# A change to a kernel

A Trainium2 kernel in Tile. Each change is traced through the code before it is run; then its result is given, and at the end why.

## The inputs

From the reference program:

~~~python
D_MODEL = 1024
BATCH = 1
SEQ = 256
DEPTH = 1
GRID_W = 64
CTX_LEN = 256
HEAD_DIM = 64
KV_HEADS = 2
A_HEADS = 8
B_HEADS = 8
GROUP = A_HEADS // KV_HEADS
Q_BLOCK = 128
WINDOW = 128
BAND = Q_BLOCK + 2 * WINDOW
ROPE_HALF = HEAD_DIM // 2
ROPE_THETA = 10000.0
N_EXPERTS = 32
TOP_K = 4
D_EXPERT = D_MODEL
SWIGLU_ALPHA = 1.702
SWIGLU_LIMIT = 7.0
RMS_EPS = 1e-6
ATTN_SCALE = HEAD_DIM ** -0.5
NEG_INF = -1e30
KV_W = KV_HEADS * HEAD_DIM
Q_A = A_HEADS * HEAD_DIM
Q_B = B_HEADS * HEAD_DIM
KV_COLS = 4 * KV_W
IN_COLS = KV_COLS + Q_A + Q_B + 2 * D_MODEL
kernel_name = 'hybrid_gated_gqa_window_moe_dit_block'
_drawn_inputs = setup_inputs
def setup_inputs(seed: int = 0) -> dict:
    key = jax.random.key(seed)
    ks = jax.random.split(key, 22)
    L, D = DEPTH, D_MODEL
    def nrm(k, shape, scale):
        return jax.random.normal(k, shape, jnp.float32) * scale
    return {
        'x': nrm(ks[0], (BATCH, SEQ, D), 1.0),
        'c': nrm(ks[1], (BATCH, D), 1.0),
        'ctx': nrm(ks[2], (BATCH, CTX_LEN, D), 1.0),
        'c_ctx': nrm(ks[3], (D,), 1.0),
        'w_mod': nrm(ks[4], (L, D, 6 * D), 0.5 * D ** -0.5),
        'b_mod': nrm(ks[5], (L, 6 * D), 0.01),
        'norm1_g': 1.0 + nrm(ks[6], (L, D), 0.02),
        'norm2_g': 1.0 + nrm(ks[7], (L, D), 0.02),
        'w_in': nrm(ks[8], (L, D, IN_COLS), D ** -0.5),
        'q_norm_g': 1.0 + nrm(ks[9], (L, HEAD_DIM), 0.02),
        'k_norm_g': 1.0 + nrm(ks[10], (L, HEAD_DIM), 0.02),
        'sink': nrm(ks[11], (L, B_HEADS), 0.5),
        'w_br_a': nrm(ks[12], (L, Q_A, D), Q_A ** -0.5),
        'w_br_b': nrm(ks[13], (L, Q_B, D), Q_B ** -0.5),
        'w_o': nrm(ks[14], (L, D, D), D ** -0.5),
        'w_router': nrm(ks[15], (L, D, N_EXPERTS), D ** -0.5),
        'b_router': nrm(ks[16], (L, N_EXPERTS), 0.01),
        'w_e1': nrm(ks[17], (L, N_EXPERTS, D, 2 * D_EXPERT), D ** -0.5),
        'b_e1': nrm(ks[18], (L, N_EXPERTS, 2 * D_EXPERT), 0.01),
        'w_e2': nrm(ks[19], (L, N_EXPERTS, D_EXPERT, D), D_EXPERT ** -0.5),
        'b_e2': nrm(ks[20], (L, N_EXPERTS, D), 0.01),
        'final_g': 1.0 + nrm(ks[21], (D,), 0.02),
    }
def setup_inputs(seed=0):
    import zlib
    import numpy as np
    out = dict(_drawn_inputs(seed))
    spreads = {}
    factors = {'ctx': 2.775,
     'b_mod': 3.109,
     'norm1_g': 8.0,
     'norm2_g': 3.688,
     'q_norm_g': 8.0,
     'k_norm_g': 8.0,
     'sink': 8.0,
     'b_router': 4.85,
     'b_e1': 23.485,
     'b_e2': 64.0,
     'final_g': 7.346}
    for name, (base, spread) in spreads.items():
        noise = np.random.default_rng([zlib.crc32(name.encode()), seed]).standard_normal(out[name].shape)
        drawn = base * np.exp(spread * noise) if base else spread * noise
        out[name] = __import__('jax').numpy.asarray(drawn.astype(out[name].dtype))
    for name, factor in factors.items():
        out[name] = (out[name] * factor).astype(out[name].dtype)
    return out
~~~

## The kernel

This version passes the check below. Parts that the changes do not touch are left out, as marked.

~~~python
from contextlib import ExitStack
import concourse.bass as bass
import concourse.tile as tile
from concourse import mybir
from concourse._compat import with_exitstack
F32 = mybir.dt.float32
F32R = mybir.dt.float32r
BF16 = mybir.dt.bfloat16
I32 = mybir.dt.int32
AF = mybir.ActivationFunctionType
ALU = mybir.AluOpType
AX = mybir.AxisListType
# ... lines 13 to 21 left out
N_RING_A = 5
N_RING_B = 8
C_ID, C_IOTA, C_BD, C_BD2, C_TRI, C_COS, C_SIN, C_MK, C_END = 0, 128, 192, 320, 834, 322, 578, 962, 1218
C_KEEP = 192
V_CC, V_N1G, V_N2G, V_QG, V_BM, V_END = 0, 16, 24, 32, 36, 84
@with_exitstack
def tile_dit_block(ctx: ExitStack, tc: tile.TileContext, xcT, consts, small, rows,
                   w_mod, w_in, w_br, w_o, w_r, w1, b1, w2, b2, out):
    nc = tc.nc
    ctx.enter_context(tc.manual_schedule())
    per = ctx.enter_context(tc.tile_pool(name="per", bufs=1))
    ring_a = ctx.enter_context(tc.tile_pool(name="ring_a", bufs=N_RING_A))
    dram = ctx.enter_context(tc.tile_pool(name="dram", bufs=1, space=DRAM))
    late = ExitStack()
    pieces = []
    for i in range(8):
        pieces.append(("mod0", i, w_mod[i]))
    def ins(*ids):
        pieces.extend(("in", i, w_in[i]) for i in ids)
    def mods(*ids):
        pieces.extend(("mod", i, w_mod[8 + i]) for i in ids)
    ins(2, 6, 3, 7), mods(0), ins(4, 8), mods(1), ins(5, 9, 0, 1), mods(2), ins(10), mods(3), ins(11)
    mods(4, 5), ins(12)
    mods(6, 7, 8), ins(13), mods(9, 10, 11, 12)
    pieces.append(("br", 0, w_br[0]))
    mods(13)
    pieces.append(("br", 1, w_br[1]))
    mods(14, 15)
    for i in range(2, 4):
        pieces.append(("br", i, w_br[i]))
    for i in range(4):
        pieces.append(("wo", i, w_o[i]))
    def w1s(e, ks):
        pieces.extend(("w1", (e, k), w1[e, k]) for k in ks)
    def w2s(e):
        pieces.extend(("w2", (e, k), w2[e, k]) for k in range(4))
    w1s(0, range(8))
    for e in range(NE - 2):
        w1s(e + 1, range(2))
        w2s(e)
        w1s(e + 1, range(2, 8))
# ... lines 63 to 82 stand in the diff
    def take(kind, idx):
        return held[kind, idx][0]
    def done(kind, idx):
# ... lines 86 to 109 stand in the diff
    keep = per.tile([128, C_KEEP], F32, name="keep")
    nc.sync.dma_start(out=keep, in_=consts[:, 0:C_KEEP])
    ident, iota = keep[:, C_ID:C_ID + 128], keep[:, C_IOTA:C_IOTA + 64]
    tanh = [per.tile([128, 4, 256], F32, name=f"tanh{i}", tag="t4", bufs=4) for i in range(4)]
    tmk = tanh[2].rearrange("p a b -> p (a b)")[:, 0:C_END - C_TRI]
    sinkb = f1.tile([128, 8], F32, name="sinkb")
    def const(c, n):
        return cst[:, c - C_KEEP:c - C_KEEP + n]
    bd, bd2 = const(C_BD, 128), const(C_BD2, 2)
    cos, sin = const(C_COS, 256), const(C_SIN, 256)
    ones = per.tile([128, 128], F32, name="ones")
    nc.vector.memset(ones, 1.0)
    ones_b = per.tile([128, 128], BF16, name="ones_b")
    nc.vector.memset(ones_b, 1.0)
    eps = per.tile([128, 1], F32, name="eps")
    nc.vector.memset(eps, EPS)
    tri = per.tile([128, 128], BF16, name="tri")
    id_b = f1.tile([128, 128], BF16, name="id_b")
    mk_b = f1.tile([128, 2, 128], BF16, name="mk_b")
    junk = per.tile([128, 1], F32, name="junk")
    cc = sm[:, V_CC:V_CC + 16].rearrange("p (k r) -> p k r", r=2)
    th = f1.tile([128, 8, 2], F32, name="th")
    nc.scalar.activation(out=th, in_=cc, func=AF.Tanh, scale=0.5)
    cmod = f1.tile([128, 8, 32], F32, name="cmod", tag="t1", bufs=5)
    nc.vector.memset(cmod, 0.0)
    nc.vector.scalar_tensor_tensor(out=th, in0=th, scalar=1.0, in1=cc, op0=ALU.add, op1=ALU.mult)
    nc.vector.tensor_scalar(out=cmod[:, :, 0:2], in0=th, scalar1=0.5, scalar2=None, op0=ALU.mult)
    ssp = ps1.tile([128, 512], F32, name="ssp", tag="y")
    for k in range(8):
        sq = f1.tile([128, 256], F32, name="sq", tag="t1", bufs=5)
        v = xn[0][:, k, :]
# ... lines 141 to 145 left out
    def inv_norm(ps):
        r = f1.tile([128, 256], F32, name="rinv", tag="t1", bufs=5)
        nc.scalar.activation(out=r, in_=ps, func=AF.Sqrt, bias=eps, scale=1.0 / 1024)
# ... lines 149 to 151 left out
    for k in range(8):
        v = xn[0][:, k, :]
        (nc.gpsimd if k >= 6 else nc.vector).tensor_tensor(out=v, in0=v, in1=rinv, op=ALU.mult)
    mod_ps = ps1.tile([128, 512], F32, name="mod", tag="tp", bufs=3)
    for k in range(8):
# ... lines 157 to 161 left out
        if k == 3:
            nc.sync.dma_start(out=cst, in_=consts[:, C_KEEP:C_TRI])
            nc.sync.dma_start(out=tmk, in_=consts[:, C_TRI:C_END])
            nc.sync.dma_start(out=sinkb, in_=rows[0:1, 0:8].to_broadcast([128, 8]))
        if k == 4:
            nc.sync.dma_start(out=xn[1], in_=xcT[1])
            for h in range(2):
# ... lines 169 to 172 left out
                nc.scalar.copy(out=crow[:, 512 * h:512 * h + 512], in_=cps)
    msb = per.tile([128, 512], F32, name="msb", tag="msb")
    nc.vector.tensor_copy(msb, mod_ps)
    mtp = ps1.tile([128, 4, 128], F32, name="mtp", tag="tp", bufs=3)
    for b in range(4):
        nc.tensor.transpose(mtp[:, b, :], msb[:, 128 * b:128 * b + 128], ident)
    mod0 = f1.tile([128, 2, 16], F32, name="mod0")
# ... lines 180 to 184 left out
    moda = per.tile([128, 32], F32, name="moda")
# ... lines 186 to 190 left out
    def mod_end(t):
        mod_left[t // 2] -= 1
        while mod_first[0] < 16 and not mod_left[mod_first[0]]:
# ... lines 194 to 200 left out
    def mod_p():
        t, w = mod_start()
        nc.gpsimd.tensor_tensor(out=w, in0=w, in1=crow, op=ALU.mult)
        mod_sum.append((t, w))
# ... lines 205 to 208 left out
    a1 = f1.tile([128, 2, 8], F32, name="a1")
# ... lines 210 to 212 left out
    h_hi = [hx_hi, f1.tile([128, 8, 256], F32R, name="hc_hi", tag="hc", bufs=2)]
    h_lo = [hx_lo, f1.tile([128, 8, 256], F32R, name="hc_lo", tag="hc", bufs=2)]
    def modulate(r, ks):
        for k in ks:
            v = xn[r][:, k, :]
            if r == 0:
# ... lines 219 to 222 left out
                nc.vector.tensor_tensor(out=h_lo[r][:, k, :], in0=v, in1=h_hi[r][:, k, :].bitcast(F32),
                                        op=ALU.subtract)
            else:
# ... lines 226 to 228 left out
                lo_pend.append(k)
    lo_pend = []
    def modulate_lo():
        while lo_pend:
            k = lo_pend.pop(0)
            nc.vector.scalar_tensor_tensor(out=h_lo[1][:, k, :], in0=xn[1][:, k, :], scalar=mod0[:, 1, k:k + 1],
                                           in1=h_hi[1][:, k, :].bitcast(F32), op0=ALU.add, op1=ALU.subtract)
    n_split = [0]
    def split(src, share):
        n = n_split[0]
        n_split[0] += 1
        hl = per.tile([128, 2048], F32R, name="whl", tag="whl", bufs=3)
        hi, lo = hl[:, 0:1024], hl[:, 1024:2048]
        nc.scalar.copy(out=hi, in_=src)
        (nc.vector if n % share == share - 1 else nc.gpsimd).tensor_tensor(out=lo, in0=src, in1=hi.bitcast(F32),
                                                               op=ALU.subtract)
        return hi, lo
    def mm3(ps, lt, rt, start, stop):
        nc.tensor.matmul(ps, lt[0], rt[0], start=start, stop=False)
        nc.tensor.matmul(ps, lt[0], rt[1], start=False, stop=False)
        nc.tensor.matmul(ps, lt[1], rt[0], start=False, stop=stop)
# ... lines 250 to 252 left out
    halves += [("br", i, b) for i, b in br_order] + [("wo", i, b) for i in range(4) for b in range(2)]
# ... lines 254 to 265 left out
    def proj(i, b, rs, ps=None, between=None, mid=None):
        w = weights("in", i, b, 8)
        if ps is None:
            n_proj[0] += 1
            if n_proj[0] % 2:
                ps = ps1.tile([128, 512], F32, name="mm", tag="mm")
            else:
                ps = ps1.tile([128, 512], F32, name="mm", tag="s", bufs=3)
        for r in rs:
            for k in range(8):
                mm3(ps[:, 256 * r:256 * r + 256], [t[:, k, :] for t in w],
                    (h_hi[r][:, k, :], h_lo[r][:, k, :]), k == 0, k == 7)
            if mid and r == rs[0]:
                mid()
        if between:
            between()
        after("in", i, b)
        return ps
    shuf = [(i + 16) % 32 for i in range(32)]
    vt = f1.tile([128, 4, 256], F32, name="vt")
    ssq = ps1.tile([128, 24], F32, name="ssq", tag="y")
    LO, HI = slice(0, 64), slice(64, 128)
    def rotate(dst, src, nm):
        c, s = rope[nm]
        sh = f1.tile([128, 256], F32, name="sh", tag="t1", bufs=5)
        nc.vector.stream_shuffle(out=sh, in_=src, mask=shuf)
        nc.vector.tensor_tensor(out=dst, in0=src, in1=c, op=ALU.mult)
        nc.vector.tensor_tensor(out=sh, in0=sh, in1=s, op=ALU.mult)
        nc.vector.tensor_tensor(out=dst, in0=dst, in1=sh, op=ALU.add)
    sq_pend = []
    def flush_sq():
        while sq_pend:
            c, sq = sq_pend.pop(0)
            for qt in range(2):
                nc.tensor.matmul(ssq[:, 8 * qt + 2 * c:8 * qt + 2 * c + 2], sq[:, 128 * qt:128 * qt + 128], bd2,
                                 start=True, stop=True)
    q_pend = []
# ... lines 303 to 312 stand in the diff
        if len(sq_pend) > 1:
            flush_sq()
        if c < 4:
            sq = f1.tile([128, 256], F32, name="sqq", tag="t1", bufs=5)
            nc.scalar.activation(out=sq, in_=ps[:, 0:256], func=AF.Square)
            sq_pend.append((c, sq))
        q = f1.tile([128, 256], F32, name="q", tag="t1", bufs=5)
        rotate(q, ps[:, 0:256], "q" if c < 4 else "b")
# ... lines 321 to 331 stand in the diff
    def scores(u, i):
# ... lines 333 to 343 stand in the diff
        st = f1.tile([128, 4], F32, name="st", tag="st", bufs=12)
        nc.vector.reduce_max(st[:, 0:1], ps, axis=AX.X)
        p = P_t[u][:, i, :]
        if br == 0:
            col = 2 * c + kv
            nc.vector.tensor_tensor(out=st[:, 1:2], in0=st[:, 0:1], in1=nrs[:, 8 * qt + col:8 * qt + col + 1], op=ALU.mult)
            nc.scalar.activation(out=p, in_=ps, func=AF.Exp, bias=st[:, 1:2],
                                 scale=rs[:, 8 * qt + col:8 * qt + col + 1], accum_out=st[:, 2:3])
        else:
            h = 4 * kv + c
            nc.vector.tensor_scalar(out=st[:, 1:2], in0=st[:, 0:1], scalar1=-0.125,
                                    scalar2=nsink[:, h:h + 1], op0=ALU.mult, op1=ALU.min)
            nc.scalar.activation(out=p, in_=ps, func=AF.Exp, bias=st[:, 1:2], scale=0.125,
                                 accum_out=st[:, 2:3])
            nc.scalar.activation(out=st[:, 3:4], in_=sinkb[:, h:h + 1], func=AF.Exp, bias=st[:, 1:2])
        norm_pend.append((u, st))
        st_t[u, i] = st
        norm_p(1)
    norm_pend = []
    st_t = {}
    def norm_p(left=0):
        while len(norm_pend) > left:
            u, st = norm_pend.pop(0)
            if u >= 4:
                nc.vector.tensor_tensor(out=st[:, 2:3], in0=st[:, 2:3], in1=st[:, 3:4], op=ALU.add)
            nc.vector.reciprocal(st[:, 2:3], st[:, 2:3])
    def turn(u, i):
        qt, kv = divmod(i, 2)
        if i == 0:
            PT_t[u] = f1.tile([128, 2, 4, 256], F32, name="PT", tag="hc", bufs=2)
        p = P_t[u][:, i, :]
# ... lines 375 to 377 left out
        dst = PT_t[u][:, kv, :, 128 * qt:128 * qt + 128]
        if i % 2:
            nc.vector.tensor_copy(dst, tp)
        else:
            nc.scalar.copy(out=dst, in_=tp)
    def weigh(u):
        br = u // 4
        y = ps1.tile([128, 512], F32, name="y", tag="y")
        for qt in range(2):
            for kv in range(2):
                nc.tensor.matmul(y[64 * kv:64 * kv + 64, 256 + 128 * qt:384 + 128 * qt],
                                 st_t.pop((u, 2 * qt + kv))[:, 2:3].to_broadcast([128, 64]), ident,
                                 start=True, stop=True)
        for kc in range(4):
            for kv in range(2):
                nc.tensor.matmul(y[64 * kv:64 * kv + 64, 0:256],
                                 vt[:, kc, 128 * br + 64 * kv:128 * br + 64 * kv + 64],
                                 PT_t[u][:, kv, kc, :], start=(kc == 0), stop=(kc == 3))
        r = f1.tile([128, 256], F32, name="r", tag="t1", bufs=5)
        y_pend.extend([
            lambda: nc.scalar.copy(out=r, in_=y[:, 256:512]),
            lambda: nc.vector.tensor_tensor(out=r, in0=y[:, 0:256], in1=r, op=ALU.mult),
            lambda: nc.scalar.copy(out=y_hi[:, u, :], in_=r),
            lambda: nc.vector.tensor_tensor(out=y_lo[:, u, :], in0=r, in1=y_hi[:, u, :].bitcast(F32),
                                            op=ALU.subtract)])
    y_pend = []
    def y_steps(n):
        for _ in range(min(n, len(y_pend))):
            y_pend.pop(0)()
    def gate(m):
        ps = proj(6 + m // 2, m % 2, (0,), between=q_store)
        nc.scalar.activation(out=tanh[m // 4][:, m % 4, :], in_=ps[:, 0:256], func=AF.Tanh, scale=0.5)
    prep(0)
    modulate(0, range(4))
    prep(1)
    modulate(0, range(4, 8))
    prep(2)
    rope = {"b": (cos, sin)}
    def rope_table(nm, col):
        tb = rope_t[nm]
        for j, t in enumerate((cos, sin)):
            nc.vector.tensor_scalar(out=tb[:, j, :], in0=t, scalar1=sm[:, V_QG + col + j:V_QG + col + j + 1],
                                    scalar2=None, op0=ALU.mult)
# ... lines 421 to 428 stand in the diff
            nc.vector.tensor_copy(tri, tmk[:, 0:128])
            nc.vector.tensor_scalar(out=nsink, in0=sinkb, scalar1=-1.0, scalar2=None, op0=ALU.mult)
            nc.vector.tensor_copy(id_b, ident)
            nc.vector.tensor_copy(mk_b, tmk[:, 128:384].rearrange("p (a b) -> p a b", a=2))
            rope_table("k", 2)
        if c in (1, 2):
            for i in (2 * c - 2, 2 * c - 1):
                nc.scalar.activation(out=csq[i], in_=xn[1][:, 2 * i:2 * i + 2, :].rearrange("p a b -> p (a b)"),
                                     func=AF.Square)
        elif c == 3:
            for i in (0, 2):
                nc.gpsimd.tensor_tensor(out=csq[i], in0=csq[i], in1=csq[i + 1], op=ALU.add)
        elif c == 4:
            nc.gpsimd.tensor_tensor(out=csq[0], in0=csq[0], in1=csq[2], op=ALU.add)
        elif c == 5:
            csp = ps1.tile([128, 512], F32, name="csp", tag="tp", bufs=3)
            for i in range(2):
                nc.tensor.matmul(csp[:, 0:256], ones, csq[0][:, 256 * i:256 * i + 256], start=(i == 0), stop=(i == 1))
            rinv_c = inv_norm(csp[:, 0:256])
        elif c > 5:
            modulate_lo()
            modulate(1, range(3 * c - 18, 3 * c - 15))
        if c < 6:
            gate(c)
            if 0 < c < 5:
                mod_v()
    flush_sq()
    gate(6)
    modulate_lo()
    modulate(1, (6, 7))
    gate(7)
    modulate_lo()
# ... lines 461 to 467 stand in the diff
        for t in range(4):
            nc.tensor.matmul(ssq[:, 16 + 2 * t:18 + 2 * t], k0[:, 128 * t:128 * t + 128], bd2, start=True, stop=True)
        nc.scalar.activation(out=rall, in_=ssq, func=AF.Sqrt, bias=eps, scale=1.0 / 64)
        nc.scalar.activation(out=junk, in_=eps, func=AF.Exp)
        nc.vector.reciprocal(rall, rall)
        nc.vector.tensor_copy(k2.rearrange("p (t d) -> p t d", t=8),
                              rall[:, 16:24].unsqueeze(2).to_broadcast([128, 8, 64]))
    kb = proj(0, 1, (0, 1), ps1.tile([128, 512], F32, name="kb", tag="s", bufs=3), mid=k_sums)
    mod_p()
    rotate(k1[:, 0:256], kb[:, 0:256], "b")
    nc.scalar.copy(out=k1[:, 256:512], in_=kb[:, 256:512])
    k_parts(1, k1)
    nrs = f1.tile([128, 16], F32, name="nrs")
    rs = f1.tile([128, 16], F32, name="rs")
    nc.vector.tensor_scalar(out=nrs, in0=rall[:, 0:16], scalar1=-0.125, scalar2=None, op0=ALU.mult)
    nc.vector.tensor_scalar(out=rs, in0=rall[:, 0:16], scalar1=0.125, scalar2=None, op0=ALU.mult)
    vps = [ps1.tile([128, 512], F32, name="vps", tag=("tp", "tp", "s", "mm")[t],
                    bufs=(3, 3, 3, 1)[t]) for t in range(4)]
    def v_half(b, mid):
        w = weights("in", 1, b, 4)
        for t in range(4):
            r, o = t // 2, 128 * (t % 2)
            for kk in range(4):
                k = 4 * b + kk
                mm3(vps[t][:, 0:256], (h_hi[r][:, k, o:o + 128], h_lo[r][:, k, o:o + 128]),
                    (w[0][:, kk, :], w[1][:, kk, :]), k == 0, k == 7)
            if t == 1:
                mid()
        after("in", 1, b)
    def k_norm():
        rkp = ps1.tile([128, 512], F32, name="rkp", tag="tp", bufs=3)
        for t in range(4):
            nc.tensor.matmul(rkp[:, 128 * t:128 * t + 128], k2[:, 128 * t:128 * t + 128], ident, start=True,
                             stop=True)
        nc.scalar.copy(out=k0, in_=rkp)
        nc.vector.tensor_tensor(out=k2, in0=ka, in1=k0, op=ALU.mult)
        rotate(k0[:, 0:256], k2[:, 0:256], "k")
        nc.scalar.activation(out=k0[:, 256:512], in_=k2[:, 256:512], func=AF.Copy,
                             scale=sm[:, V_QG + 2:V_QG + 3])
    gp = [None, None]
    def gate_half(m, n):
        i, b = 6 + m // 2, m % 2
        if n == 0:
            gp[0] = ps1.tile([128, 512], F32, name="mm", tag="mm")
            gp[1] = weights("in", i, b, 8)
        ps, w = gp
        for k in range(4 * n, 4 * n + 4):
            mm3(ps[:, 0:256], [t[:, k, :] for t in w], (h_hi[0][:, k, :], h_lo[0][:, k, :]), k == 0, k == 7)
        if n:
            nc.scalar.activation(out=tanh[m // 4][:, m % 4, :], in_=ps[:, 0:256], func=AF.Tanh, scale=0.5)
# ... lines 518 to 523 stand in the diff
        if t % 2:
            nc.scalar.copy(out=vt[:, t, :], in_=vps[t][:, 0:256])
        else:
            nc.vector.tensor_copy(vt[:, t, :], vps[t][:, 0:256])
    mod_p()
    for i in range(4):
        scores(0, i)
        if i in (1, 2):
            gate_half(8, i - 1)
        if i == 1:
            mod_v()
            mod_a()
    mod_v()
    mod_a()
    g2_dram = dram.tile([1, 1024], F32, name="g2_dram")
    def br_prod(br, m, w, ps, d):
        mm = m % 2
        for k in range(4):
            mm3(ps[:, 0:256], [v[:, k, 128 * mm:128 * mm + 128] for v in w],
                (y_hi[:, 4 * br + k, :], y_lo[:, 4 * br + k, :]), k == 0, k == 3)
        g = 8 * br + m
        nc.vector.scalar_tensor_tensor(out=d, in0=tanh[g // 4][:, g % 4, :], scalar=1.0,
                                       in1=ps[:, 0:256], op0=ALU.add, op1=ALU.mult)
    for u in range(8):
        for i in range(4):
            y_steps((1, 0, 1, 2)[i])
            turn(u, i)
            if u < 7:
                scores(u + 1, i)
            else:
                norm_p()
            if u and i == 1:
                weigh(u - 1)
            if i < 2 and u < 7:
                gate_half(9 + u, i)
            elif i > 1 and u == 7:
                if i == 2:
                    d0 = per.tile([128, 512], F32, name="d0", tag="msb")
                    w = weights("br", 0, 0, 4)
                ps = ps1.tile([128, 512], F32, name="mm", tag="mm")
                br_prod(0, i - 2, w, ps, d0[:, 256 * i - 512:256 * i - 256])
                if i == 3:
                    after("br", 0, 0)
            if i == 0:
                mod_p()
                if u % 2:
                    mod_v()
            elif i == 1:
                mod_v()
                if u == 6:
# ... lines 574 to 589 stand in the diff
    nc.scalar.dma_start(out=wr, in_=w_r)
    brb = moe.tile([128, 32], F32, name="brb")
    nc.scalar.dma_start(out=brb, in_=rows[0:1, 32:64].to_broadcast([128, 32]))
    pump()
    be1 = moe.tile([128, 512], F32, name="be1")
    nc.scalar.dma_start(out=be1, in_=b1)
    m_hi = moe.tile([128, 8, 256], F32R, name="m_hi", tag="m8", bufs=2)
    m_lo = moe.tile([128, 8, 256], F32R, name="m_lo", tag="m8", bufs=2)
    br_out = {0: [d0[:, 0:256], d0[:, 256:512]]}
    def merge(i, br):
        w = weights("br", i, br, 4)
        for mm in range(2):
            ps = ps2.tile([128, 512], F32, name="br", tag=("xg", "sp")[mm], bufs=2)
            d = moe.tile([128, 256], F32, name="mt", tag="TT" if (i, br) == (1, 0) else "mt",
                         bufs=2 if (i, br) == (1, 0) else 4)
            br_prod(br, 2 * i + mm, w, ps, d)
            br_out.setdefault(i, []).append(d)
        after("br", i, br)
        if br:
            t = br_out.pop(i)
            for mm in range(2):
                m = 2 * i + mm
                nc.vector.tensor_tensor(out=t[mm], in0=t[mm], in1=t[2 + mm], op=ALU.add)
                nc.scalar.copy(out=m_hi[:, m, :], in_=t[mm])
                nc.vector.tensor_tensor(out=m_lo[:, m, :], in0=t[mm], in1=m_hi[:, m, :].bitcast(F32),
                                        op=ALU.subtract)
    merge(1, 0)
    modb = moe.tile([128, 32], F32, name="modb")
# ... lines 618 to 621 left out
    g2t = moe.tile([8, 128], F32, name="g2t", tag="SW", bufs=1)
    nc.vector.tensor_copy(g2t, gp2[0:8, 0:128])
    nc.gpsimd.dma_start(out=g2_dram.rearrange("o (b p) -> (o b) p", b=8), in_=g2t)
    g1h = moe.tile([128, 8], F32, name="g1h")
    nc.vector.tensor_scalar(out=g1h, in0=modb[:, 0:8], scalar1=0.5, scalar2=None, op0=ALU.mult)
    sh2 = modb[:, 8:16]
    a2 = moe.tile([128, 8], F32, name="a2")
    nc.vector.scalar_tensor_tensor(out=a2, in0=modb[:, 16:24], scalar=1.0, in1=sm[:, V_N2G:V_N2G + 8],
                                   op0=ALU.add, op1=ALU.mult)
    for i, br in br_order[3:]:
        merge(i, br)
    z = per.tile([128, 2, 1024], F32, name="z", tag="y8", bufs=2)
    acc = per.tile([128, 2, 1024], F32, name="acc", tag="y8", bufs=2)
    rl = ps2.tile([128, 512], F32, name="rl", tag="y")
    rt = moe.tile([128, 2], F32, name="rt")
    mask = moe.tile([128, 2, 32], F32, name="mask")
    mask_b = moe.tile([128, 2, 32], BF16, name="mask_b")
    comb = moe.tile([128, 2, 32], F32, name="comb")
    rankm = moe.tile([128, 2, 32], F32, name="rankm")
    lb = moe.tile([128, 32], F32, name="lb")
    def stats(m, zt, sq):
        tp = ps2.tile([128, 4, 128], F32, name="tz", tag="tp")
        for tb in range(2):
            s = slice(128 * tb, 128 * tb + 128)
            nc.tensor.matmul(rl[:, 64 + tb:65 + tb], sq[:, s], ones[:, 0:1], start=(m == 0 and tb == 0),
                             stop=(m == 7), skip_group_check=True)
            nc.tensor.matmul(rl[:, 32 * tb:32 * tb + 32], zt[:, s], wr[:, m, :], start=False, stop=(m == 7),
                             skip_group_check=True)
        for tb in range(2):
            nc.tensor.transpose(tp[:, tb, :], zt[:, 128 * tb:128 * tb + 128], ident)
        nc.scalar.copy(out=z[:, :, 128 * m:128 * m + 128], in_=tp[:, 0:2, :])
    def bias1(e):
        u = ps2.tile([128, 2, 512], F32, name="u", tag="u")
        for ch in range(4):
            c0 = 64 * (ch // 2)
            nc.tensor.matmul(u[c0:c0 + 64, ch % 2, :], ident[:, 4 * e + ch:4 * e + ch + 1].to_broadcast([128, 64]),
                             be1, start=True, stop=False)
        return u
    pend = None
    for m in range(8):
        w = weights("wo", m // 2, m % 2, 8)
        ps = ps2.tile([128, 512], F32, name="o", tag="xg", bufs=2)
        for k in range(8):
# ... lines 665 to 671 stand in the diff
        sq = moe.tile([128, 256], F32, name="sq2", tag="mt", bufs=4)
        nc.scalar.activation(out=sq, in_=x1T[:, m, :], func=AF.Square)
        zt = moe.tile([128, 256], F32, name="zt", tag="mt", bufs=4)
        nc.vector.tensor_scalar(out=zt, in0=x1T[:, m, :], scalar1=a2[:, m:m + 1], scalar2=None, op0=ALU.mult)
        if pend:
            stats(*pend)
        pend = (m, zt, sq)
        if m == 1:
            lp = ps2.tile([128, 512], F32, name="lp", tag="sp", bufs=2)
            for k in range(8):
                nc.tensor.matmul(lp[:, 0:32], sh2[:, k:k + 1].to_broadcast([128, 128]), wr[:, k, :],
                                 start=(k == 0), stop=(k == 7))
            nc.vector.tensor_tensor(out=lb, in0=lp[:, 0:32], in1=brb, op=ALU.add)
    stats(*pend)
# ... lines 686 to 692 stand in the diff
    nc.gpsimd.dma_start(out=be2, in_=b2)
    nc.gpsimd.dma_start(out=fg, in_=rows[0:1, 1024:2048].to_broadcast([128, 1024]))
    nc.scalar.activation(out=rt, in_=rl[:, 64:66], func=AF.Sqrt, bias=eps, scale=1.0 / 1024)
    nc.scalar.activation(out=junk, in_=eps, func=AF.Exp)
    u0 = bias1(0)
    def x1_back(tb):
        for h in range(2):
            tp = ps2.tile([128, 4, 128], F32, name="tx", tag="sp", bufs=2)
            for b in range(4):
                nc.tensor.transpose(tp[:, b, :], x1T[:, 4 * h + b, 128 * tb:128 * tb + 128], ident)
            nc.scalar.copy(out=acc[:, tb, 512 * h:512 * h + 512], in_=tp.rearrange("p a b -> p (a b)"))
    x1_back(0)
    nc.vector.reciprocal(rt, rt)
    lg = moe.tile([128, 2, 40], F32, name="lg")
    rp = moe.tile([128, 2, 40], F32, name="rp")
    m8 = moe.tile([128, 2, 8], F32, name="top8")
    nm = moe.tile([128, 2, 2], F32, name="nm")
    nc.gpsimd.memset(lg[:, :, 32:40], LOW)
    for tb in range(2):
        nc.vector.scalar_tensor_tensor(out=lg[:, tb, 0:32], in0=rl[:, 32 * tb:32 * tb + 32],
                                       scalar=rt[:, tb:tb + 1], in1=lb, op0=ALU.mult, op1=ALU.add)
    for tb in range(2):
        nc.vector.max(out=m8[:, tb, :], in_=lg[:, tb, 0:32])
    nc.vector.tensor_scalar(out=nm[:, :, 0], in0=m8[:, :, 0], scalar1=-1.0, scalar2=None, op0=ALU.mult)
    nc.vector.memset(m8[:, :, 4:8], LOW)
    for tb in range(2):
        nc.vector.match_replace(out=rp[:, tb, :], in_to_replace=m8[:, tb, :], in_values=lg[:, tb, :], imm_value=-LOW)
# ... lines 720 to 729 left out
    spare.append(x1)
    pump()
# ... lines 732 to 734 left out
    def pick(p):
        S = moe.tile([128, 2, 128], F32, name="S", tag="S", bufs=2)
# ... lines 737 to 747 left out
    cmax = moe.tile([128, 1], F32, name="cmax")
    cint = moe.tile([128, 1], I32, name="cint")
    nc.vector.reduce_max(cmax, cp, axis=AX.X)
    nc.vector.tensor_copy(cint, cmax)
    def gather(p):
        S = SS.pop(p)
        XT[p] = per.tile([128, 8, 128], F32, name="XT", tag="t4", bufs=4)
# ... lines 755 to 764 left out
    def spread(p, es):
        sw = moe.tile([128, 2, 128], F32, name="SW", tag="SW", bufs=1)
        for tb in range(2):
            for j, e in enumerate(es):
# ... lines 769 to 774 left out
        TT[p] = moe.tile([128, 2, 128], F32, name="TT", tag="TT", bufs=2)
        nc.scalar.copy(out=TT[p], in_=tp[:, 0:2, :])
# ... lines 777 to 800 left out
    def act_turn(e, aT=None):
# ... lines 802 to 807 left out
        nc.scalar.copy(out=aT, in_=tp)
        return aT
    def gemm2(e, aT, between=None):
        p, j = divmod(e, 2)
        y = ps2.tile([128, 512], F32, name="y", tag="y")
        if j == 0 and e < NE - 2:
            YY[p] = per.tile([128, 1024], F32, name="YY", tag="t4", bufs=4)
# ... lines 815 to 824 left out
        if e >= NE - 2:
            YY[e] = per.tile([128, 512], F32, name="YL", tag="t4", bufs=4)
# ... lines 827 to 847 left out
    def settle():
        ctp = ps2.tile([128, 512], F32, name="ctp", tag="tp")
        combT = moe.tile([32, 256], F32, name="combT")
# ... lines 851 to 853 left out
        for tb in range(2):
            for h in range(2):
# ... lines 856 to 858 left out
                t = per.tile([128, 512], F32, name="bt", tag="msb")
# ... lines 860 to 889 left out
        gemm2(e, aT)
        gemm1(e + 1, u, range(2, 8), steps(e + 1))
        act(e + 1, u)
    e0, e1 = NE - 2, NE - 1
    aT = []
    scatter(NE // 2 - 2, (0,))
    u = bias1(e1)
    gemm1(e1, u, (0,))
    aT0 = act_turn(e0)
    gemm1(e1, u, (1,))
    scatter(NE // 2 - 2, (1,))
    gemm1(e1, u, range(2, 8), steps(e1))
    act(e1, u)
    g2x = per.tile([128, 512], F32, name="g2x", tag="msb")
    for h in range(2):
        nc.vector.tensor_copy(g2x[64 * h:64 * h + 64, :], g2[64 * h:64 * h + 64, 512 * h:512 * h + 512])
    gemm2(e0, aT0, {2: lambda: aT.append(act_turn(e1, per.tile([128, 4, 128], F32, name="aTL", tag="t4", bufs=4)))})
    gemm2(e1, aT[0], {0: lambda: scatter_one(e0, 0), 1: lambda: scatter_one(e0, 1)})
    cnt = nc.values_load(cint[0:1, 0:1], min_val=0, max_val=256)
    with tc.If(cnt > CAP):
        over = moe.tile([128, 2, 32], F32, name="over")
        od = dram.tile([2, 32, 128], F32, name="od")
        for tb in range(2):
            nc.vector.tensor_scalar(out=over[:, tb, :], in0=rankm[:, tb, :], scalar1=float(CAP), scalar2=None,
                                    op0=ALU.is_ge)
# ... lines 915 to 923 stand in the diff
                                    op0=ALU.mult)
            for k in range(8):
                tp = ps2.tile([128, 4, 128], F32, name="th", tag="tp")
                nc.tensor.transpose(tp[:, 0, :], z[:, tb, 128 * k:128 * k + 128], ident)
                nc.vector.tensor_scalar(out=h2T[:, k, 128 * tb:128 * tb + 128], in0=tp[:, 0, :],
                                        scalar1=sh2[:, k:k + 1], scalar2=None, op0=ALU.add)
# ... lines 930 to 947 stand in the diff
                aT = per.tile([128, 8, 128], F32, name="ATd", tag="t4", bufs=4)
                for ch in range(4):
                    u = ps2.tile([128, 512], F32, name="ud", tag="xg", bufs=2)
                    for k in range(8):
                        nc.tensor.matmul(u, h2T[:, k, 128 * tb:128 * tb + 128], ws[k][:, 512 * ch:512 * ch + 512],
                                         start=(k == 0), stop=(k == 7))
                    t = tmp4
                    ub, a = t[:, 0, :], t[:, 1, :]
                    nc.vector.tensor_tensor(out=ub, in0=u, in1=bb[:, 512 * ch:512 * ch + 512], op=ALU.add)
                    nc.vector.tensor_scalar(out=ub[:, 0:256], in0=ub[:, 0:256], scalar1=LIMIT, scalar2=None,
                                            op0=ALU.min)
                    nc.scalar.activation(out=a[:, 0:256], in_=ub[:, 0:256], func=AF.Sigmoid, scale=ALPHA)
                    nc.vector.tensor_scalar(out=ub[:, 256:512], in0=ub[:, 256:512], scalar1=LIMIT, scalar2=-LIMIT,
                                            op0=ALU.min, op1=ALU.max)
                    nc.vector.tensor_tensor(out=a[:, 0:256], in0=a[:, 0:256], in1=ub[:, 0:256], op=ALU.mult)
                    nc.vector.scalar_tensor_tensor(out=a[:, 256:512], in0=ub[:, 256:512], scalar=1.0,
                                                   in1=a[:, 0:256], op0=ALU.add, op1=ALU.mult)
                    tp = ps2.tile([128, 4, 128], F32, name="td", tag="tp")
                    for b in range(2):
                        nc.tensor.transpose(tp[:, b, :], a[:, 256 + 128 * b:384 + 128 * b], ident)
                    nc.scalar.copy(out=aT[:, 2 * ch:2 * ch + 2, :], in_=tp[:, 0:2, :])
                for h in range(2):
                    s = slice(512 * h, 512 * h + 512)
                    y = ps2.tile([128, 512], F32, name="yd", tag="sp", bufs=2)
                    for k in range(8):
                        nc.tensor.matmul(y, aT[:, k, :], vs[k // 2][:, k % 2, s], start=(k == 0), stop=(k == 7))
                    t = per.tile([128, 512], F32, name="bt", tag="msb")
# ... lines 975 to 980 left out
    fin = moe.tile([128, 2, 4], F32, name="fin")
    for tb in range(2):
        scatter_one(e1, tb)
        sq = per.tile([128, 1024], F32, name="sqf", tag="t4", bufs=4)
# ... lines 985 to 989 left out
    for tb in range(2):
        res = per.tile([128, 1024], F32, name="res", tag="t4", bufs=4)
# ... lines 992 to 998 left out
    late.close()
def _constants():
# ... lines 1001 to 1006 left out
    c[:, C_TRI:C_TRI + 128] = i[:, None] < i[None, :]
    c[:, C_IOTA:C_IOTA + 64] = np.arange(64)[None, :]
    inv = np.float32(10000.0) ** (-(np.arange(16, dtype=np.float32) * np.float32(2.0) / np.float32(32)))
# ... lines 1010 to 1018 left out
def _pack(a):
# ... lines 1020 to 1038 left out
    pair = lambda w: np.ascontiguousarray(
        w.reshape(w.shape[:-2] + (w.shape[-2] // 256, 2, 128, w.shape[-1])).swapaxes(-3, -2)
    ).reshape(w.shape[:-2] + (w.shape[-2] // 256, 128, 2 * w.shape[-1]))
# ... lines 1042 to 1066 left out
def kernel(**inputs):
# ... lines 1068 to 1071 left out
    args = [nc.dram_tensor(n, arrays[n].shape, F32, kind="ExternalInput").ap() for n in _ORDER]
    args.append(nc.dram_tensor("out", (256, 1024), F32, kind="ExternalOutput").ap())
# ... lines 1074 to 1077 left out
~~~

## The check

Each version is built for the chip and then run in the instruction-level simulator with its race detector on. The run must end, and the outputs must be finite and agree with the reference within bounds. A version can fail by a data race, a semaphore race, a deadlock, NaN or inf, wrong values, a read of memory that it has not written, or a refusal by the build. The simulator fills memory that was never written with NaN and refuses most reads of bytes that still belong to an earlier tile. Tile gives a tile its slot at its first write; tiles of one tag take their slots in the order in which the code first writes them, while other ready work may be reordered; a deadlock over slots is found when the kernel is built.

## Change 1, to the kernel above

~~~diff
--- before.py
+++ after.py
@@ -63,20 +63,19 @@
     w1s(NE - 1, range(8))
     w2s(NE - 2)
     w2s(NE - 1)
-    state = {"next": 0, "a": N_RING_A, "b": 0, "ring_b": None}
+    state = {"next": 0, "a": N_RING_A}
     spare = []
     n_done = [0]
     held = {}
     def pump():
-        while state["next"] < len(pieces) and (state["a"] or state["b"] or spare):
+        while state["next"] < len(pieces) and (state["a"] or spare):
             kind, idx, src = pieces[state["next"]]
-            which = "a" if state["a"] else "b" if state["b"] else "c"
-            if which == "c":
+            which = "a" if state["a"] else "b"
+            if which == "b":
                 t = spare.pop(0)
             else:
-                pool = ring_a if which == "a" else state["ring_b"]
-                t = pool.tile([128, 2048], F32, name="ring_" + which, tag="ring_" + which)
-                state[which] -= 1
+                t = ring_a.tile([128, 2048], F32, name="ring_a", tag="ring_a")
+                state["a"] -= 1
             nc.sync.dma_start(out=t, in_=src)
             held[kind, idx] = (t, which)
             state["next"] += 1
@@ -86,24 +85,30 @@
         n_done[0] += 1
         assert pieces[n_done[0] - 1][:2] == (kind, idx), (pieces[n_done[0] - 1][:2], kind, idx)
         t, which = held.pop((kind, idx))
-        if which == "c":
+        if which == "b":
             spare.append(t)
         else:
-            state[which] += 1
+            state["a"] += 1
+        pump()
+    def big(i, dtype=F32, shape=(128, 2048), name="ring_b"):
+        return per.tile(list(shape), dtype, name=name, tag=f"big{i}")
+    def grow(*ids):
+        spare.extend(big(i) for i in ids)
         pump()
     fr = ExitStack()
     f1 = fr.enter_context(tc.tile_pool(name="f1", bufs=1))
     ps1 = fr.enter_context(tc.tile_pool(name="ps1", bufs=1, space=PSUM))
-    hx_hi = f1.tile([128, 8, 256], F32R, name="hx_hi")
-    hx_lo = f1.tile([128, 8, 256], F32R, name="hx_lo")
-    Q = f1.tile([128, 8, 2, 256], F32R, name="Q")
-    K = f1.tile([128, 2, 2, 2, 512], F32R, name="K")
-    rope_t = {n: f1.tile([128, 2, 256], F32, name="rope_" + n) for n in "qk"}
-    cst = f1.tile([128, C_TRI - C_KEEP], F32, name="cst")
+    hx_hi = big(5, F32R, (128, 8, 256), "hx_hi")
+    hx_lo = big(6, F32R, (128, 8, 256), "hx_lo")
+    Q = [big(1 + 2 * i, F32R, (128, 4, 2, 256), "Q") for i in range(2)]
+    K = [big(2 + 2 * i, F32R, (128, 2, 2, 512), "K") for i in range(2)]
+    tabs = big(0, name="tabs")
+    cst = tabs[:, 0:C_TRI - C_KEEP]
+    rope_t = {n: tabs[:, 1024 + 512 * i:1536 + 512 * i].rearrange("p (j c) -> p j c", j=2) for i, n in enumerate("qk")}
     crow = f1.tile([128, 1024], F32, name="crow")
     sm = per.tile([128, V_END], F32, name="sm")
     nc.scalar.dma_start(out=sm, in_=small)
-    xn = [f1.tile([128, 8, 256], F32, name="xn", tag="p", bufs=2) for _ in range(2)]
+    xn = [per.tile([128, 8, 256], F32, name="xn", tag="bigp", bufs=2) for _ in range(2)]
     for i in range(2):
         nc.sync.dma_start(out=xn[0][:, 4 * i:4 * i + 4, :], in_=xcT[0][:, 4 * i:4 * i + 4, :])
     pump()
@@ -303,10 +308,10 @@
     def q_store():
         while q_pend:
             c, q = q_pend.pop(0)
-            nc.scalar.copy(out=Q[LO, c, 0, :], in_=q[LO])
-            nc.scalar.copy(out=Q[HI, c, 1, :], in_=q[HI])
-            nc.vector.tensor_tensor(out=Q[HI, c, 0, :], in0=q[LO], in1=Q[LO, c, 0, :].bitcast(F32), op=ALU.subtract)
-            nc.vector.tensor_tensor(out=Q[LO, c, 1, :], in0=q[HI], in1=Q[HI, c, 1, :].bitcast(F32), op=ALU.subtract)
+            nc.scalar.copy(out=Q[c // 4][LO, c % 4, 0, :], in_=q[LO])
+            nc.scalar.copy(out=Q[c // 4][HI, c % 4, 1, :], in_=q[HI])
+            nc.vector.tensor_tensor(out=Q[c // 4][HI, c % 4, 0, :], in0=q[LO], in1=Q[c // 4][LO, c % 4, 0, :].bitcast(F32), op=ALU.subtract)
+            nc.vector.tensor_tensor(out=Q[c // 4][LO, c % 4, 1, :], in0=q[HI], in1=Q[c // 4][HI, c % 4, 1, :].bitcast(F32), op=ALU.subtract)
     def q_chunk(c):
         i, b = 2 + c // 2, c % 2
         ps = proj(i, b, (0,), between=q_store)
@@ -321,11 +326,11 @@
         q_pend.append((c, q))
     def k_parts(br, k):
         for kv, own, other in ((0, LO, HI), (1, HI, LO)):
-            nc.scalar.copy(out=K[own, br, kv, 0, :], in_=k[own])
-            nc.vector.tensor_copy(K[other, br, kv, 0, :], k[own])
-            nc.vector.tensor_tensor(out=K[own, br, kv, 1, :], in0=k[own],
-                                    in1=K[own, br, kv, 0, :].bitcast(F32), op=ALU.subtract)
-            nc.vector.tensor_copy(K[other, br, kv, 1, :], K[own, br, kv, 1, :].bitcast(F32))
+            nc.scalar.copy(out=K[br][own, kv, 0, :], in_=k[own])
+            nc.vector.tensor_copy(K[br][other, kv, 0, :], k[own])
+            nc.vector.tensor_tensor(out=K[br][own, kv, 1, :], in0=k[own],
+                                    in1=K[br][own, kv, 0, :].bitcast(F32), op=ALU.subtract)
+            nc.vector.tensor_copy(K[br][other, kv, 1, :], K[br][own, kv, 1, :].bitcast(F32))
     y_hi = per.tile([128, 8, 256], F32R, name="y_hi", tag="y8", bufs=2)
     y_lo = per.tile([128, 8, 256], F32R, name="y_lo", tag="y8", bufs=2)
     P_t, PT_t = {}, {}
@@ -333,11 +338,11 @@
         qt, kv = divmod(i, 2)
         br, c = divmod(u, 4)
         if i == 0:
-            P_t[u] = f1.tile([128, 4, 512], F32, name="P", tag="p", bufs=2)
+            P_t[u] = per.tile([128, 4, 512], F32, name="P", tag="bigp", bufs=2)
         ps = ps1.tile([128, 512], F32, name="s", tag="s", bufs=3)
-        q = Q[:, u, kv, 128 * qt:128 * qt + 128]
-        nc.tensor.matmul(ps, q, K[:, br, kv, 0, :], start=True, stop=False)
-        nc.tensor.matmul(ps, q, K[:, br, kv, 1, :], start=False, stop=(br == 0))
+        q = Q[br][:, c, kv, 128 * qt:128 * qt + 128]
+        nc.tensor.matmul(ps, q, K[br][:, kv, 0, :], start=True, stop=False)
+        nc.tensor.matmul(ps, q, K[br][:, kv, 1, :], start=False, stop=(br == 0))
         if br:
             o = 128 * (1 - qt)
             nc.tensor.matmul(ps[:, o:o + 128], id_b, mk_b[:, qt, :], start=False, stop=True)
@@ -421,8 +426,8 @@
         rope[nm] = (tb[:, 0, :], tb[:, 1, :])
     rope_table("q", 0)
     nsink = f1.tile([128, 8], F32, name="nsink")
-    csq = [f1.tile([128, 512], F32, name="csq", tag="t2", bufs=3) for _ in range(3)]
-    csq.append(per.tile([128, 512], F32, name="csq", tag="msb"))
+    csq = [f1.tile([128, 512], F32, name="csq", tag="t2", bufs=2) for _ in range(2)]
+    csq += [tanh[3].rearrange("p a b -> p (a b)")[:, 512 * i:512 * i + 512] for i in range(2)]
     for c in range(8):
         q_chunk(c)
         if c == 0:
@@ -461,7 +466,8 @@
     ka = proj(0, 0, (0, 1), ps1.tile([128, 512], F32, name="ka", tag="s", bufs=3), between=q_store)
     mod_v()
     mod_v()
-    k0, k1, k2 = (f1.tile([128, 512], F32, name="kt", tag="t2", bufs=3) for _ in range(3))
+    k0, k2 = (f1.tile([128, 512], F32, name="kt", tag="t2", bufs=2) for _ in range(2))
+    k1 = tabs[:, 1024:1536]
     nc.scalar.activation(out=k0, in_=ka, func=AF.Square)
     rall = f1.tile([128, 24], F32, name="rall")
     def k_sums():
@@ -518,6 +524,7 @@
             after("in", i, b)
     v_half(0, k_norm)
     k_parts(0, k0)
+    grow(0)
     mod_v()
     v_half(1, lambda: None)
     for t in (3, 2, 1, 0):
@@ -574,16 +581,20 @@
                     mod_v()
             elif i == 3:
                 mod_a()
+        if u == 2:
+            grow(1, 2)
+        elif u == 6:
+            grow(3, 4, 5, 6)
+            spare.append(per.tile([128, 2048], F32, name="ring_b", tag="bigp", bufs=2))
+            pump()
     y_steps(4)
     weigh(7)
     y_steps(4)
     nc.scalar.activation(out=junk, in_=eps, func=AF.Sqrt)
     fr.close()
-    ring_b = late.enter_context(tc.tile_pool(name="ring_b", bufs=N_RING_B, reuse_waits="tile"))
-    state["ring_b"], state["b"] = ring_b, N_RING_B
     moe = late.enter_context(tc.tile_pool(name="moe", bufs=1, reuse_waits="tile"))
     ps2 = late.enter_context(tc.tile_pool(name="ps2", bufs=1, space=PSUM, reuse_waits="tile"))
-    x1 = moe.tile([128, 2048], F32, name="x1")
+    x1 = per.tile([128, 2048], F32, name="x1", tag="bigp", bufs=2)
     x1T = x1.rearrange("p (k c) -> p k c", k=8)
     nc.scalar.dma_start(out=x1T, in_=xcT[0])
     wr = moe.tile([128, 8, 32], F32, name="wr")
@@ -665,7 +676,7 @@
             mm3(ps[:, 0:256], [v[:, k, :] for v in w], (m_hi[:, k, :], m_lo[:, k, :]), k == 0, k == 7)
         after("wo", m // 2, m % 2)
         if m == 5:
-            spare.append(per.tile([128, 2048], F32, name="ring_c", tag="whl", bufs=3))
+            spare.append(per.tile([128, 2048], F32, name="ring_b", tag="whl", bufs=3))
             pump()
         nc.vector.scalar_tensor_tensor(out=x1T[:, m, :], in0=ps[:, 0:256], scalar=g1h[:, m:m + 1],
                                        in1=x1T[:, m, :], op0=ALU.mult, op1=ALU.add)
@@ -686,7 +697,7 @@
     gf = per.tile([128, 2048], F32, name="gf", tag="whl", bufs=3)
     g2, fg = gf[:, 0:1024], gf[:, 1024:2048]
     tmp4 = per.tile([128, 4, 512], F32, name="tmp", tag="whl", bufs=3)
-    spare.extend([moe.tile([128, 2048], F32, name="ring_c", tag="m8", bufs=2) for _ in range(2)])
+    spare.extend([moe.tile([128, 2048], F32, name="ring_b", tag="m8", bufs=2) for _ in range(2)])
     pump()
     nc.gpsimd.dma_start(out=g2, in_=g2_dram[0:1, :].to_broadcast([128, 1024]))
     be2 = moe.tile([32, 1024], F32, name="be2")
@@ -915,9 +926,8 @@
         nc.vector.tensor_tensor(out=over, in0=over, in1=comb, op=ALU.mult)
         for tb in range(2):
             nc.sync.dma_start(out=od[tb].rearrange("e t -> t e"), in_=over[:, tb, :])
-        def ring(w):
-            n = "ring_" + w
-            return (ring_a if w == "a" else ring_b).tile([128, 2048], F32, name=n, tag=n)
+        def ring_a_tile():
+            return ring_a.tile([128, 2048], F32, name="ring_a", tag="ring_a")
         h2T = x1T
         for tb in range(2):
             nc.vector.tensor_scalar(out=z[:, tb, :], in0=z[:, tb, :], scalar1=rt[:, tb:tb + 1], scalar2=None,
@@ -930,18 +940,18 @@
         def body(e):
             ws = []
             for k in range(8):
-                w = ring("b")
+                w = big(k) if k < 7 else per.tile([128, 2048], F32, name="ring_b", tag="bigp", bufs=2)
                 nc.sync.dma_start(out=w, in_=w1[bass.ds(e, 1), k].rearrange("e p n -> (e p) n"))
                 ws.append(w)
             vs = []
             for k in range(4):
-                w = ring("a")
+                w = ring_a_tile()
                 nc.sync.dma_start(out=w, in_=w2[bass.ds(e, 1), k].rearrange("e p n -> (e p) n"))
                 vs.append(w.rearrange("p (k c) -> p k c", k=2))
             cv = moe.tile([128, 2], F32, name="cv")
             for tb in range(2):
                 nc.sync.dma_start(out=cv[:, tb:tb + 1], in_=od[tb][bass.ds(e, 1)].rearrange("e t -> t e"))
-            bb = ring("a")
+            bb = ring_a_tile()
             bsrc = b1.rearrange("(e c) n -> e (c n)", c=4)
             nc.sync.dma_start(out=bb, in_=bsrc[bass.ds(e, 1)].to_broadcast([128, 2048]))
             for tb in range(2):
~~~

### Trace

1. The hunks, in order.
- Pump state: `"b"` and `"ring_b"` go. The second source is now `spare`, marked `"b"`.
- `done`, `big`, `grow`: seven one-slot tags `big0`..`big6` appear in `per`.
- hx_hi and hx_lo move to big5 and big6, Q to big1 and big3, K to big2 and big4. cst and the rope tables move into `tabs` (big0), and xn into `bigp` with two slots.
- `q_store`, `k_parts` and `scores` are re-indexed, and P uses `bigp`.
- `csq`: two t2 tiles plus two halves of tanh[3].
- `k1` becomes `tabs[:, 1024:1536]`, and t2 has two slots.
- `grow(0)` follows `k_parts(0, k0)`. `grow(1, 2)` comes at u 2; `grow(3, 4, 5, 6)` and a `bigp` tile come at u 6.
- The pool ring_b goes, and x1 takes a `bigp` slot.
- Names change at m == 5 and m8. The overflow branch uses `big(k)`, one `bigp` tile and `ring_a_tile`.

2. Pump bookkeeping. `held[kind, idx] = (t, which)` stores "a" or "b". `done` returns "b" to `spare` and otherwise adds one to `state["a"]`. No printed line still reads `state["b"]`, `state["ring_b"]` or `"c"`. In phase 1 the loop has five ring slots as before, then 6, 8 and 13. The old count after `fr.close()` was 5 + 8 = 13. The piece order is untouched, so the assertion in `done` sees the same sequence, and no `take` can find fewer pieces than before.

3. Shapes. Each big slot is 2048 fp32, or 8192 bytes. hx is 8*256 = 2048, Q[i] is 4*2*256 = 2048, and K[i] is 2*2*512 = 2048, so all fit exactly. In `tabs`, cst takes 834 - 192 = 642 columns. Rope q takes 1024:1536 and rope k takes 1536:2048, each split j=2 by 256. The highest const is C_SIN, columns 386:642. Nothing overlaps.

4. Space. Phase 1 before: 16 + 16 + 16 KiB for hx, Q and K, 4 for rope, 2568 bytes for cst, 16 for p and 6 for t2, which is 78,344 bytes. After: 7*8192 + 2*8192 + 4096 = 77,824 bytes. In phase 2, ring_b 64 KiB and x1 8 KiB become 72 KiB in `per`, which is equal. Neither phase grows.

5. Index mapping. For u = 5, br = 1 and c = 1, the read is Q[1][:, 1, kv]. `q_store` with c = 5 writes Q[1][LO/HI, 1, ...], which agrees. For u = 3 it is Q[0][:, 3], written with c = 3. `K[br][own, kv, 0, :]` drops br from the middle of the old index, and the matmul reads `K[br][:, kv, 0, :]` and `K[br][:, kv, 1, :]`. Both halves of the partitions are written for both kv. Partition slices and engines are the old ones, so no new operand starts in another quadrant.

6. Does `k1` destroy a table still needed? Columns 1024:1536 hold rope q. The "q" rotation runs only for c < 4, in `q_chunk`. The first write of k1 is `rotate(k1[:, 0:256], kb[:, 0:256], "b")`, after all eight chunks. It reads cos and sin from columns 130:642, disjoint from k1. `k_norm` needs rope k at 1536:2048, which is intact. The write after read is inside one tile, and Tile tracks it.

7. Is `tabs` read after `grow(0)`? Its readers are bd2 in `flush_sq` and `k_sums`, cos and sin in both "b" rotations, rope k in `k_norm` (called as `mid` of `v_half(0, k_norm)`), and k1 in `k_parts(1, k1)`. All stand above `grow(0)`. `k_parts(0, k0)` reads k0, a t2 tile. Later scores use id_b, mk_b, nsink, rs and nrs, all f1 tiles filled earlier. `bd` has no printed reader; the lines left out cannot be checked. The weight DMA therefore waits only for instructions already issued, so the sync queue forms no cycle.

8. csq. The entries are t2, t2, tanh[3] columns 0:512 and 512:1024. At c = 1 squares fill csq[0] and csq[1]; at c = 2 they fill csq[2] and csq[3]. At c = 3 gpsimd adds pairs (0,1) and (2,3), and at c = 4 it adds 0 and 2. At c = 5 `csp` reads csq[0]. Is tanh[3] wanted meanwhile? `gate(c)` reaches m = 7 at most, which is tanh[1]. tmk is in tanh[2]. tanh[3] gets its gate values at m = 12, in `gate_half(9 + u, i)` with u = 3. All operands are SBUF, legal for gpsimd. The t4 tag has four slots for four tiles.

9. t2 with two slots. k0 is first written by Square after `ka`, when csq[0] and csq[1] were last read at c = 5 and c = 3. k2 is first written in `k_sums`. Only two are live, so no third request blocks.

10. `grow(1, 2)` stands at the end of trip u = 2. There `scores(u + 1, i)` has issued scores(3, 0..3), the last users of Q[0] and K[0]. From u = 3 on, `scores(4, ...)` uses Q[1] and K[1] in big3 and big4. The releases lie above the DMAs.

11. `grow(3, 4, 5, 6)` at the end of u = 6: scores(7, 0..3) are issued, freeing big3 and big4. `gate_half(9 + u, i)` with u = 6 is m = 15, the last reader of h_hi[0] and h_lo[0]. At u = 7 the branch calls `br_prod`, which reads y_hi, y_lo and `br` weights. big5 and big6 are free.

12. `bigp` in sequence: xn[0], xn[1], P0..P7, spare, x1. P_t[7] is first written in trip u = 6, needing P_t[5] released, and turn(5, 3) was in trip 5. The spare tile needs P_t[6], whose last printed use is turn(6, 3), above. x1 needs P_t[7], last used by turn(7, 3) before `fr.close()`. The x1 DMA on the scalar queue waits for PE work whose own inputs are earlier on that queue, so no cycle arises. P_t[0] meets xn as under the old tag `p`.

13. Is moe over f1 safe? moe now starts where f1 lay. It carries `reuse_waits="tile"`, and f1's last readers, the `y_steps(4)` items, were issued before `fr.close()`.

14. Overflow branch. `big(0)`..`big(6)` replace spare tiles whose last weights ended with gemm2(e1). ws[7] wants a `bigp` slot while `h2T = x1T` stays live. Two slots: one holds x1, the other the finished spare tile, so one is free. If `body` were traced again, the earlier ws[7] would be the released one, since slots come from a free pool; the loop line is left out. Five `ring_a_tile` calls match five slots. Reads of `ws[k]` follow their DMAs.

15. Engine neighbours. No new compute instruction is added; only operands move. DMA into slots formerly read by PE is ordered by Tile's semaphores. The Trainium skill's DMA page says a queue does not order DMAs, and a reused spare tile is overwritten only after its compute readers, which themselves waited for the load.

16. Weighing. Bytes, indices and lifetimes agree everywhere printed. The riskiest new access is the weight DMA into big0 over `tabs`. It is closed by `grow(0)` standing after `v_half(0, k_norm)` and `k_parts(1, k1)`. Next is ws[7] beside the live x1, closed by the two `bigp` slots. The remaining doubt lies in unseen readers of `bd`. The forecast is that the version passes.

Verdict before the run: it passes the check (chance of passing: 87 in 100).

### Result

The version passed the check.

## Why change 1 passed

A near version deadlocked:

~~~text
DeadlockException: Deadlock detected!
Tile ring_b_6423 (needed by I-6424, InstDMACopy from kernel.py::948) is waiting for a slot of tag 'big1' of pool 'per' (bufs=1); all of that tag's slots are held by ring_b_6409.
If the tiles on a line above must be live at the same time, raise bufs= for their tag or give some of them another tag.
  line 1088, in kernel: with tile.TileContext(nc) as tc:
~~~

From that version to this one:

~~~diff
--- before.py
+++ after.py
@@ -927,10 +927,6 @@
         for tb in range(2):
             nc.sync.dma_start(out=od[tb].rearrange("e t -> t e"), in_=over[:, tb, :])
-        turn_b = [0]
-        def ring(w):
-            if w == "a":
-                return ring_a.tile([128, 2048], F32, name="ring_a", tag="ring_a")
-            turn_b[0] += 1
-            return big(turn_b[0] % 7)
+        def ring_a_tile():
+            return ring_a.tile([128, 2048], F32, name="ring_a", tag="ring_a")
         h2T = x1T
         for tb in range(2):
@@ -945,10 +941,10 @@
             ws = []
             for k in range(8):
-                w = ring("b")
+                w = big(k) if k < 7 else per.tile([128, 2048], F32, name="ring_b", tag="bigp", bufs=2)
                 nc.sync.dma_start(out=w, in_=w1[bass.ds(e, 1), k].rearrange("e p n -> (e p) n"))
                 ws.append(w)
             vs = []
             for k in range(4):
-                w = ring("a")
+                w = ring_a_tile()
                 nc.sync.dma_start(out=w, in_=w2[bass.ds(e, 1), k].rearrange("e p n -> (e p) n"))
                 vs.append(w.rearrange("p (k c) -> p k c", k=2))
@@ -956,5 +952,5 @@
             for tb in range(2):
                 nc.sync.dma_start(out=cv[:, tb:tb + 1], in_=od[tb][bass.ds(e, 1)].rearrange("e t -> t e"))
-            bb = ring("a")
+            bb = ring_a_tile()
             bsrc = b1.rearrange("(e c) n -> e (c n)", c=4)
             nc.sync.dma_start(out=bb, in_=bsrc[bass.ds(e, 1)].to_broadcast([128, 2048]))
~~~

In the overflow branch, `body(e)` keeps eight w1 tiles in `ws` until the `ud` matmuls read `ws[k]`, so eight slots must be free together. The tags `big0` to `big6` have one slot each and give only seven. The line that keeps this right is `w = big(k) if k < 7 else per.tile([128, 2048], F32, name="ring_b", tag="bigp", bufs=2)`: k 0 to 6 take seven different tags, and k = 7 goes to `bigp`. There `x1`, still read as `h2T`, holds one of two slots, and the other belonged to the streaming tile appended at u = 6, whose weights are finished.

The near version called `big(turn_b[0] % 7)` after adding one. Its eight calls asked for tags 1, 2, 3, 4, 5, 6, 0 and then 1 again. The first `big1` tile was still due to be read by the matmuls that come after all eight loads, so its slot could not be released. That fits the message: `ring_b_6423`, needed by a DMA, waits for `big1`, whose only slot `ring_b_6409` holds. The rule, that one tag's `bufs` must cover its tiles live together, comes from the message and from the code's `tag=f"big{i}"`.

On a chip. No chip run of this version is shown, and a pass in the simulator leaves that open.

The trace in hindsight. The forecast was right. Step 14 decided it: it placed ws[7] in the free `bigp` slot beside x1, though it never said outright that eight live tiles face seven one-slot tags. Step 16 ranked ws[7] only second, behind the load over `tabs`; the near run shows it was the tight place.

Recounted: 78,344 and 77,824 bytes, 642 columns, and 5, 6, 8 and 13 slots hold. Step 7's list of `tabs` readers is incomplete: `rope_table` also reads cos and sin, and the "q" rotation for c < 4 reads rope q; both stand above `grow(0)`. Step 7 also left readers of `bd` in omitted lines, and step 14 left the loop line of `body`. The pass settles these for the simulator's build and run: no slot cycle and no stale read of `tabs`.

To carry over. When a pool with N slots under one tag is replaced by separate one-slot tags, count the tiles a loop keeps live together and check that its index never returns to a tag before the last reader of the earlier tile.
